# A change to a kernel

A Trainium2 kernel in Tile. Each change is traced through the code before it is run; then its result is given, and at the end why.

## The inputs

From the reference program:

~~~python
D_MODEL = 2048
BATCH = 1
SEQ = 512
DEPTH = 1
D_MIX = D_MODEL
D_RNN = D_MIX // 2
RNN_BLOCKS = 16
RNN_BLOCK = D_RNN // RNN_BLOCKS
CONV_WIDTH = 4
LRU_C = 8.0
MLA_HEADS = 8
QK_NOPE = 128
QK_ROPE = 64
V_HEAD = 128
D_ATT = MLA_HEADS * V_HEAD
Q_LORA = 512
KV_LORA = 512
ROPE_THETA = 10000.0
Q_BLOCK = 128
EPS = 1e-6
IN_SPLITS = (D_RNN, D_RNN, Q_LORA, KV_LORA, QK_ROPE, D_ATT)
D_IN = D_RNN + D_RNN + Q_LORA + KV_LORA + QK_ROPE + D_ATT
ADA_SCALE = 0.5
PLE_DIM = 256
A_HEADS = 16
A_KV_GROUPS = 4
A_REP = A_HEADS // A_KV_GROUPS
HEAD_DIM = 64
A_WIDTH = A_HEADS * HEAD_DIM
A_KV_WIDTH = A_KV_GROUPS * HEAD_DIM
CMP_LEN = 32
CMP_STRIDE = 16
CMP_RATIO = CMP_LEN // CMP_STRIDE
SEL_BLOCK = 64
SEL_TOP_N = 16
WINDOW = 512
FORCE_BONUS = 1000.0
B_WIDTH = D_MODEL // 2
B_GROUPS = 8
B_GROUP_DIM = B_WIDTH // B_GROUPS
B_CHUNK = 128
N_BRANCHES = 2
NEG = -1e30
IN_WIDTH = int(sum(IN_SPLITS_2))
SPLIT_IDX = [int(c) for c in np.cumsum(IN_SPLITS_2)[:-1]]
def setup_inputs(seed=0):
    out = dict(first_inputs(seed))
    for name, value in second_inputs(seed + 1).items():
        if name != "x":
            out[name + "_2"] = value
    return out
def setup_inputs(seed=0):
    import zlib
    import numpy as np
    out = dict(_drawn_inputs(seed))
    spreads = {}
    factors = {'b_ada': 5.397,
     'conv_b': 8.0,
     'b_rg_a': 64.0,
     'b_rg_x': 58.193,
     'q_a_norm': 8.0,
     'w_uq': 3.67,
     'kv_a_norm': 8.0,
     'q_norm_nope': 8.0,
     'q_norm_rope': 8.0,
     'k_norm_nope': 8.0,
     'k_norm_rope': 8.0,
     'norm_g_2': 2.845,
     'cmp_pe_k_2': 8.0,
     'cmp_w1_k_2': 4.585,
     'cmp_w2_k_2': 4.825,
     'cmp_pe_v_2': 28.473,
     'ln_v_g_2': 8.0,
     'ln_v_b_2': 32.836,
     'sgu_b_2': 6.259}
    for name, (base, spread) in spreads.items():
        noise = np.random.default_rng([zlib.crc32(name.encode()), seed]).standard_normal(out[name].shape)
        drawn = base * np.exp(spread * noise) if base else spread * noise
        out[name] = __import__('jax').numpy.asarray(drawn.astype(out[name].dtype))
    for name, factor in factors.items():
        out[name] = (out[name] * factor).astype(out[name].dtype)
    return out
~~~

## The kernel

This version passes the check below. Parts that the changes do not touch are left out, as marked.

~~~python
from contextlib import ExitStack
import numpy as np
import concourse.bass as bass
import concourse.tile as tile
from concourse import mybir
F32 = mybir.dt.float32
F32R = mybir.dt.float32r
I32 = mybir.dt.int32
AF = mybir.ActivationFunctionType
OP = mybir.AluOpType
AX = mybir.AxisListType
S = 512
D = 2048
TB = S // 128
KT = D // 128
EPS = 1e-6
# ... lines 17 to 27 left out
GATEN = 0
# ... lines 29 to 33 left out
def consts():
# ... lines 35 to 40 left out
    end = np.arange(32) * 16 + 31
    ok = (t >= end[None, None, :]) & (np.arange(32) < 31)
# ... lines 43 to 46 left out
    hi = ((slope.view(np.uint32) + np.uint32(0x800)) & np.uint32(0xFFFFF000)).view(np.float32)
    lo = slope - hi
# ... lines 49 to 52 left out
    for o, n, pos in ((512, 512, np.arange(S)), (1024, 128, np.tile(end, 4))):
# ... lines 54 to 56 left out
    r[0::2, 1152:1168] = hi
    r[1::2, 1152:1168] = lo
    return {"cst": c, "rws": r}
ROWS = (("b_ada", 48), ("conv_w", 32), ("conv_b", 8), ("b_rg_a", 8), ("b_rg_x", 8), ("lam", 8), ("qa", 4), ("kva", 4),
        ("qnn", 1), ("knn", 1), ("normg", 16), ("pe_k", 16), ("pe_v", 16))
WHERE = {}
NCOL = 0
for _n, _c in ROWS:
    WHERE[_n] = NCOL
    NCOL += _c
PARTS = {0: ((0, 2, 2), (2, 8, 1), (8, 16, 1)), 8: ((0, 2, 2), (2, 8, 1), (8, 16, 1)), 16: ((0, 4, 2), (4, 8, 2), (8, 16, 1))}
# ... lines 68 to 74 stand in the diff
    def cut(ks, c0, c1, n):
        return [(k0, k1, (c, c + n)) for c in range(c0, c1, n) for k0, k1 in ks]
    w_in = [(0, 2, (0, 256)), (0, 2, (1024, 1280))]
    w_in += [(2 * g, 2 * g + 2, (0, 256), (1024, 1280)) for g in range(1, 8)]
    w_in += [(k0, k1, (c0 + j * 128, c0 + (j + n) * 128))
             for m0, c0 in SEGS for k0, k1, n in PARTS[m0] for j in range(0, 8, n) if m0 + j not in EARLY]
# ... lines 81 to 88 stand in the diff
        "w_up_b_2": cut(rows(8, 8), 0, D, 128), "w_out_2": cut(rows(KT, 8), 0, D, 128),
        "w_ple_2": cut(rows(2, 2), 0, D, 512), "w_ple_gate_2": gate}
BLOCKS = blocks()
AT = {}
for _n, _bs in BLOCKS.items():
    _o = 0
    for _b in _bs:
        AT[_n, _b] = _o
        _o += (_b[1] - _b[0]) * 128 * sum(c1 - c0 for c0, c1 in _b[2:])
def pack(w, bs):
    w = w.reshape(-1, 128, w.shape[-1])
    return np.concatenate([np.concatenate([w[k0:k1, :, c0:c1] for c0, c1 in cs], 2).transpose(1, 0, 2).reshape(-1)
                           for k0, k1, *cs in bs])
def layout(inputs):
# ... lines 103 to 106 left out
    rows = np.concatenate([a.pop(names[n]).reshape(c, 128) for n, c in ROWS])
    a["cols"] = rows.T
    a["xT"] = a.pop("x")[0].T
    a["pT"] = a.pop("p_2")[0, 0].T
    a["pos"] = a.pop("positions")[0].reshape(TB, 128).T
# ... lines 112 to 115 left out
    w = a.pop("w_ada")[0].reshape(128, 16, 3, D)
# ... lines 117 to 120 left out
class Clock:
    def __init__(self):
        self.t = dict(PE=0.0, V=0.0, A=0.0, G=0.0, Q=0.0, pipe=0.0)
        self.ready = {}
        self.cold = 0.0
# ... lines 126 to 139 left out
    def dma(self, eng, out, in_):
        t = max(self.t[eng], self.ready.get(in_.tensor.name, 0.0))
        self.t[eng] = t + (0.6 if eng != "G" else 1.0)
        n = 4.0 * np.prod(out.shape)
        self.t["pipe"] = max(self.t["pipe"], t + 0.6) + n / 360e3
        self.ready[out.tensor.name] = self.t["pipe"] + 2.0
    def known(self, a):
        return self.ready.get(a.tensor.name, 0.0)
class Sides:
    def __init__(self, clock, width):
        self.clock, self.width = clock, width
        self.active, self.queue = [], []
    def enqueue(self, g):
        self.queue.append(g)
    def spawn(self, g, wide=False):
        self.active.append([g, wide, (), 0.0])
    def late(self, e):
        return max([self.clock.known(a) for a in e[2]], default=0.0)
    def advance(self, e):
        try:
            r = next(e[0]) or ()
# ... lines 161 to 165 left out
    def admit(self):
        wide = sum(1 for e in self.active if e[1])
        while self.queue and wide < self.width:
            self.spawn(self.queue.pop(0), True)
            wide += 1
    def pump(self):
        self.admit()
        t = self.clock.t
# ... lines 174 to 178 left out
                    break
                if e not in self.active or max(t["V"], t["A"]) > t["PE"] + BACKLOG:
                    break
                if self.late(e) > t["PE"] + SLACK + e[3]:
                    break
                self.advance(e)
    def until(self, done):
        while not done():
            self.advance(min(self.active, key=self.late))
    def drain(self):
        self.admit()
# ... lines 190 to 197 stand in the diff
    V, A, T, G, Q = nc.vector, nc.scalar, nc.tensor, nc.gpsimd, nc.sync
    cp = ctx.enter_context(tc.tile_pool(name="cp", bufs=1))
    mp = ctx.enter_context(tc.tile_pool(name="mp", bufs=28))
    sp = ctx.enter_context(tc.tile_pool(name="sp", bufs=NSLOT))
    wp = ctx.enter_context(tc.tile_pool(name="wp", bufs=NW))
    pp = ctx.enter_context(tc.tile_pool(name="pp", bufs=8, space=bass.MemoryType.PSUM))
    dp = ctx.enter_context(tc.tile_pool(name="dp", bufs=1, space=bass.MemoryType.DRAM))
    clock = Clock()
    def slot(shape, name, dt=F32):
        return sp.tile(shape, dt, name=name, tag="s", padded_shape=None)
    def wslot(shape, name, dt=F32):
        return wp.tile(shape, dt, name=name, tag="w")
    def bank(name="ps", shape=(128, 512)):
        return pp.tile(list(shape), F32, name=name, tag="p")
    def small(name, n=16):
        return mp.tile([128, n], F32, name=name, tag="m")
    def dram(name, shape=(128, 512)):
        return dp.tile(list(shape), F32, name=name, tag=name)
    def f(ap):
        return ap.bitcast(F32)
    def size(a):
        return float(np.prod(a.shape[1:]))
# ... lines 220 to 223 left out
    def tt(o, a, b, op):
        V.tensor_tensor(o, a, b, op=op)
        clock.note("V", 0.07 + size(o) * 1.04e-3, [o], [a, b])
    def gtt(o, a, b, op):
        G.tensor_tensor(o, a, b, op=op)
        clock.note("G", 0.16 + size(o) * 2.08e-3, [o], [a, b])
    def ts(o, a, s1, s2, op0, op1=None):
        if op1 is None:
            V.tensor_scalar(o, a, s1, None, op0=op0)
        else:
            V.tensor_scalar(o, a, s1, s2, op0=op0, op1=op1)
        clock.note("V", 0.07 + per_lane(s1, s2) + size(o) * (1.04e-3 if psum(a) else 0.52e-3), [o], [a, s1, s2])
    def vcopy(o, a):
        V.tensor_copy(o, a)
        clock.note("V", 0.07 + size(o) * (1.04e-3 if psum(a) else 0.52e-3), [o], [a])
    def stt(o, a, s, b, op0, op1, **k):
        V.scalar_tensor_tensor(o, a, s, b, op0=op0, op1=op1, **k)
        clock.note("V", 0.07 + per_lane(s) + size(o) * 1.04e-3, [o, *k.values()], [a, s, b])
    def reduce(o, a, op, **k):
        V.tensor_reduce(o, a, AX.X, op, **k)
        clock.note("V", 0.07 + size(a) * 1.04e-3, [o], [a])
    def recip(o, a):
        V.reciprocal(o, a)
        clock.note("V", 0.07 + size(o) * 8e-3, [o], [a])
    def act(o, a, fn=AF.Identity, **k):
        A.activation(o, a, fn, **k)
        n = sum(isinstance(x, bass.AP) for x in k.values())
        clock.note("A", (0.05 if psum(a) else 0.095) + 0.093 * n + size(a) * 0.835e-3,
                   [o] + ([k["accum_out"]] if "accum_out" in k else []), [a, *k.values()])
    def mm(o, l, r, start, stop_):
        T.matmul(o, l, r, start=start, stop=stop_)
        clock.note("PE", max(0.107, size(r) * (0.419e-3 if r.dtype == F32R else 1.67e-3)), [o], [l, r])
    def tr(o, a, i):
        T.transpose(o, a, i)
        clock.note("PE", 0.112, [o], [a])
    def dma(q, o, a):
        {"Q": Q, "A": A, "G": G}[q].dma_start(o, a)
        clock.dma(q, o, a)
    def split(src, hi, lo, scale=None):
        if scale is None:
            act(hi, src, AF.Copy)
            tt(lo, src, f(hi), OP.subtract)
        else:
            act(hi, src, AF.Identity, scale=scale)
            stt(lo, src, scale, f(hi), OP.mult, OP.subtract)
    def mm3(o, lh, ll, rh, rl, start=False, stop_=False):
        mm(o, lh, rh, start, False)
        mm(o, lh, rl, False, False)
        mm(o, ll, rh, False, stop_)
# ... lines 273 to 285 left out
        for _ in range(3):
# ... lines 287 to 320 left out
    sides = Sides(clock, WIDTH)
    spine = []
    def block(w, k0, k1, *cols):
        n = sum(c1 - c0 for c0, c1 in cols)
        o = AT[w, (k0, k1, *cols)]
        return I[w][o:o + 128 * (k1 - k0) * n].rearrange("(p k n) -> p k n", p=128, n=n)
    pTh, pTl = [], []
    stores = []
    ple_d = [[dram(f"ple{b}_{c}") for c in range(4)] for b in range(TB)]
# ... lines 330 to 352 left out
    def ple_unit(c):
        def mmf(hi, lo):
            for b in range(TB):
                ps = bank("pple")
                t = slice(b * 128, (b + 1) * 128)
                for kk in range(2):
                    mm3(ps, pTh[kk][:, t], pTl[kk][:, t], hi[:, kk, :], lo[:, kk, :], kk == 0, kk == 1)
                squares((XK + (KT,) * 16)[4 * c + b])
                o = slot([128, 512], "pleo")
                act(o, ps, AF.Copy)
                stores.append((ple_d[b][c], o))
                first_group(4 * c + b - RB)
                yield
# ... lines 366 to 374 left out
    def row_rsqrt(ssum, name, keep_cols=None, flag=None):
        ps = bank("pn" + name)
# ... lines 377 to 381 left out
        ms = small("ms" + name)
# ... lines 383 to 399 left out
    def x_stats():
        acc = [slot([128, 512], "xacc") for _ in range(2)]
# ... lines 402 to 436 left out
        ps = bank("pada")
# ... lines 438 to 440 left out
    def ada_group(g):
        acc = bank("pmod")
        a = slot([128, 512], "aacc")
        a3 = a.rearrange("p (s n) -> p s n", s=2)
        for k0 in range(0, 16, 4):
            ws = [(k, ada_raw.pop((g, k))) for k in range(k0, k0 + 4)]
# ... lines 447 to 471 left out
        ps = ada_sum(a, range(4))
# ... lines 473 to 500 left out
    def ada_gate():
        ws = {}
# ... lines 503 to 512 left out
        def sums(c, a):
# ... lines 514 to 536 left out
    def early_unit(g, js=(0, 1)):
        def mmf(hi, lo):
# ... lines 539 to 555 left out
    def part_unit(k0, k1, n, m0, c0):
        def mmf(hi, lo):
            for j in range(n):
                ps = bank("pp1")
                for k in range(k0, k1):
                    s = slice(j * 128, (j + 1) * 128)
                    mm3(ps, hi[:, k - k0, s], lo[:, k - k0, s], hh[k], hl[k], k == k0, k == k1 - 1)
                    yield
                m = m0 + j
                if k0 == 0:
                    acc1[m] = slot([128, 512], f"acc{m}")
                    act(acc1[m], ps, AF.Copy)
                else:
                    tt(acc1[m], ps, acc1[m], OP.add)
                yield
# ... lines 571 to 585 left out
    def rg_prep():
        for nm, w in (("a", I["w_rg_a"][0]), ("x", I["w_rg_x"][0])):
            for half in range(2):
                t = slot([128, 4, 128], f"bd{nm}{half}")
                V.memset(t, 0.0)
                for s in range(2):
                    src = w[half * 8:(half + 1) * 8].rearrange("(m s) i j -> s i m j", s=2)[s]
# ... lines 593 to 601 left out
        act(e, z, AF.Exp, scale=-1.0)
# ... lines 603 to 615 left out
    def rg(i, xr, gr):
# ... lines 617 to 627 left out
        xh, xl = slot([128, 512], "xch", F32R), slot([128, 512], "xcl", F32R)
# ... lines 629 to 637 left out
        act(la, pr, AF.Tanh, scale=0.5, bias=rgc[:, i:i + 1])
        act(ti, pi, AF.Tanh, scale=0.5, bias=rgc[:, 8 + i:9 + i])
# ... lines 640 to 644 left out
        act(e2, la, AF.Exp, scale=2.0)
        act(a, la, AF.Exp)
        yield
        act(la, la, AF.Tanh, scale=-1.0)
        tg = slot([128, 512], "tg")
        act(tg, gr, AF.Tanh, scale=0.5)
# ... lines 651 to 655 left out
        act(e2, e2, AF.Sqrt, scale=1.0 / 16)
# ... lines 657 to 668 left out
    kl0, kl1, _ = PARTS[0][-1]
    def last_unit(m, c0, after, pre=None):
        def mmf(hi, lo):
            ps = bank("pp1")
            for k in range(kl0, kl1):
                mm3(ps, hi[:, k - kl0, :], lo[:, k - kl0, :], hh[k], hl[k], k == kl0, k == kl1 - 1)
                yield
            a = acc1.pop(m)
            tt(a, ps, a, OP.add)
            after(a)
            yield
# ... lines 680 to 683 left out
        def fn(a):
            keep["xr", i] = a
        return fn
    def after_gr(i):
        def fn(a):
            rg_start(i, keep.pop(("xr", i)), a)
        return fn
    def after_ga(h):
        def fn(a):
            sides.spawn(ga_gen(h, a))
# ... lines 694 to 697 left out
        act(t, x, AF.Tanh, scale=0.5)
# ... lines 699 to 705 left out
    for n, c in enumerate(ORDER):
        pre = start_last if n == GATEN else None
# ... lines 708 to 712 left out
    def panel_units(w, cols, lh, ll, nk, kper, after, pre=None, whole=False):
# ... lines 714 to 717 left out
        def mk(u):
            def mmf(hi, lo):
                if u == 0:
                    st["ps"] = [bank("ppan") for _ in range(TB)]
                for b in range(TB):
                    t = slice(b * 128, (b + 1) * 128)
                    for kk in range(kper):
                        k = u * kper + kk
                        mm3(st["ps"][b][:, :n], lh[k][:, t], ll[k][:, t], hi[:, kk, :], lo[:, kk, :],
                            k == 0, k == nk - 1)
                        yield
                    if u == nk // kper - 1:
                        after(b, st["ps"][b])
                        yield
            return Unit(block(w, u * kper, (u + 1) * kper, *cols), (kper, n), mmf, pre=pre if u == 0 else None)
        return [mk(u) for u in range(nk // kper)]
    def whole_units(w, cols, lh, ll, nk, n, kper, after, pre):
        ws = {}
        nu = nk // kper
        def mk(u):
            def mmf(hi, lo):
                ws[u] = (hi, lo)
                if u < nu - 1:
                    return
                for b in range(TB):
                    ps = bank("ppan")[:, :n]
                    for k in range(nk):
                        h, l = ws[k // kper]
                        mm3(ps, lh[k][:, b * 128:(b + 1) * 128], ll[k][:, b * 128:(b + 1) * 128],
                            h[:, k % kper, :], l[:, k % kper, :], k == 0, k == nk - 1)
                        yield
                    after(b, ps)
                    yield
            return Unit(block(w, u * kper, (u + 1) * kper, *cols), (kper, n), mmf,
                        pre=pre if u == 0 else None, hold=nu if u == nu - 1 else 0, half=kper * n <= 512)
# ... lines 753 to 771 left out
    for kind, o, c0, n, kper in (("q", 0, 2048, 512, 2), ("k", 0, 2560, 256, 4), ("k", 256, 2816, 320, 2)):
# ... lines 773 to 776 left out
    def rope_tables():
# ... lines 778 to 780 left out
        for j, nm in enumerate(("q_norm_rope", "k_norm_rope")):
            src = I[nm]
            dma("G", rg_[:, j, :], bass.AP(tensor=src.tensor, offset=src.offset, ap=[[0, 128], [1, 64]]))
# ... lines 784 to 812 left out
    def rope(x, n, gain):
        o = slot([128, TB, n, 64], "ropeo")
        t = slot([128, 2, TB, n, 32], "ropet")
        x3 = x.rearrange("p b n d -> p (b n) d")
# ... lines 817 to 819 left out
        x1, x2 = x[:, :, :, 0:32], x[:, :, :, 32:64]
# ... lines 821 to 829 left out
    def mla_prep(kind):
        src, g = (qc, "qa") if kind == "q" else (kvc, "kva")
        ss = small("mss")
        junk = slot([128, 512], "junk2")
        yield [src[b] for b in range(TB)]
# ... lines 835 to 850 left out
        for kk in range(4):
# ... lines 852 to 866 left out
        ps = bank("pkr")
# ... lines 868 to 875 left out
    def attend(score, scale, gate, v, po, vd, first, last):
# ... lines 877 to 897 left out
        def expo(X, ps, sm):
            p = slot([128, 512], "P")
            for j, b, s in segs_(X, ps):
                act(p[:, s], ps[:, s], AF.Exp, bias=sm[:, 4 * j:4 * j + 1], scale=scale,
                    accum_out=sm[:, 4 * j + 1:4 * j + 2])
# ... lines 903 to 912 left out
        ps = [sc(XS[0]), sc(XS[1]), None]
# ... lines 914 to 921 left out
        ps[2] = sc(XS[2])
# ... lines 923 to 971 left out
        def fn(b, ps):
            if b == 0:
                qn[hp] = {("q", 0): slot([128, TB, 128], "qn"), ("q", 1): slot([128, TB, 128], "qn"),
                          "r": slot([128, TB, 2, 64], "qr")}
            t = qn[hp]
            p2 = ps[:, :384].rearrange("p (h c) -> p h c", h=2)
            act(t["q", 0][:, b, :], p2[:, 0, 0:128], AF.Copy)
            vcopy(t["q", 1][:, b, :], p2[:, 1, 0:128])
            act(t["r"][:, b], p2[:, :, 128:192], AF.Copy)
            if b == TB - 1:
                sides.spawn(mla_q(hp, t))
# ... lines 983 to 1018 left out
        ps = bank("pqT")
# ... lines 1020 to 1023 left out
        act(h, ps, AF.Identity, scale=col(g))
# ... lines 1025 to 1027 left out
    def mla_q(hp, t):
# ... lines 1029 to 1034 left out
        x3 = t["r"].rearrange("p b n d -> p (b n) d")
# ... lines 1036 to 1042 left out
        ps = bank("pqr")
# ... lines 1044 to 1109 left out
    def out_r(m):
        def pre():
# ... lines 1112 to 1115 left out
        def mmf(hi, lo):
            ps = bank("po1")
            for k in range(8):
                mm3(ps, hi[:, k, :], lo[:, k, :], yrh[k], yrl[k], k == 0, k == 7)
                yield
            x = blk.pop(m)
            stt(x, ps, modT[:, 32 + m:33 + m], x, OP.mult, OP.add)
            dma("G", x1p_d[m], x)
            yield
# ... lines 1125 to 1130 left out
    def out_a(m):
        def pre():
            if m == 0:
                sides.drain()
# ... lines 1135 to 1138 left out
        def mmf(hi, lo):
            ps = bank("po1")
            for k in range(8):
                mm3(ps, hi[:, k, :], lo[:, k, :], yah[k], yal[k], k == 0, k == 7)
                yield
            x1 = blk.pop(("p", m))
            stt(x1, ps, modT[:, 32 + m:33 + m], x1, OP.mult, OP.add)
            dma("G", x1_d[m], x1)
            h2h[m], h2l[m] = slot([128, 512], f"h2h{m}", F32R), slot([128, 512], f"h2l{m}", F32R)
            split(x1, h2h[m], h2l[m], cols[:, WHERE["normg"] + m:WHERE["normg"] + m + 1])
            sides.spawn(sq_gen(m, x1))
            yield
        return Unit(block("w_out", 8, 16, (m * 128, (m + 1) * 128)), (8, 128), mmf, pre=pre)
    def sq_gen(m, x1):
        if m == 0:
            act(sqa["acc"], x1, AF.Square)
        else:
            sq = slot([128, 512], "sq1")
            act(sq, x1, AF.Square)
            yield [sq]
            tt(sqa["acc"], sqa["acc"], sq, OP.add)
        if m == KT - 1:
            yield [sqa["acc"]]
            yield from row_rsqrt(sqa["acc"], "2", rs2)
        yield
    rs2 = cp.tile([128, TB], F32, name="rs2")
    def need(kind):
        return lambda: sides.until(lambda: cT[kind][1][3] is not None)
    fill = [out_r(m) for m in range(KT)]
    nf = 0
    for hp, n in enumerate(FILL):
        spine += fill[nf:nf + n]
        nf += n
        if hp < 4:
            spine += panel_units("w_uq", ((hp * 384, hp * 384 + 384),), *cT["q"], 4, 2, after_q(hp), need("q"), True)
            spine += panel_units("w_ukv", ((hp * 512, hp * 512 + 512),), *cT["k"], 4, 2, after_kv(hp), need("k"), True)
    spine += [out_a(m) for m in range(KT)]
    w2 = "w_in_2"
    def bcast(src, n, off=0):
        return bass.AP(tensor=src.tensor, offset=src.offset + off, ap=[[0, 128], [1, n]])
    def ch_units(w, c0, n, after, pre=None, kt=KT, rhs=None):
        st = {}
        rh, rl = rhs or (h2h, h2l)
        def mk(u):
            def mmf(hi, lo):
                if u == 0:
                    st["ps"] = bank("pch")
                ps = st["ps"][:n]
                for kk in range(8):
                    k = u * 8 + kk
                    mm3(ps, hi[:, kk, :], lo[:, kk, :], rh[k], rl[k], k == 0, k == kt - 1)
                    yield
                if u == kt // 8 - 1:
                    after(ps)
                    yield
            return Unit(block(w, u * 8, u * 8 + 8, (c0, c0 + n)), (8, n), mmf, pre=pre if u == 0 else None)
        return [mk(u) for u in range(kt // 8)]
    def normed(ps, name, n=128, scale=None):
        x = slot([n, 512], name)
        if scale is None:
            tt(x, ps, R_["2"][:n], OP.mult)
        else:
            stt(x, ps, scale, R_["2"][:n], OP.mult, OP.mult)
        return x
    vx = {}
    sv_d = [dram(f"sv{i}") for i in range(8)]
    ob_d = [dram(f"ob{i}") for i in range(8)]
# ... lines 1206 to 1212 stand in the diff
        act(q, x, AF.Square)
        yield [q]
        ts(q, q, 0.044715, 1.0, OP.mult, OP.add)
        tt(q, q, x, OP.mult)
        yield [q]
        act(q, q, AF.Tanh, scale=c1)
        yield [q]
        stt(x, q, 1.0, x, OP.add, OP.mult, **k)
    def after_v(i):
        def fn(b, ps):
            if i == 0 and b == 0:
                vx["sum"] = small("lnsum")
                vx["left"] = 2 * TB
            o = 0
            for c0, c1 in VGL[i]:
                if c0 < 4656:
                    ts(gates[:, b, :], ps[:, o:o + c1 - c0], rs2[:, b:b + 1], 0.5, OP.mult, OP.mult)
                    if b == TB - 1:
                        sides.spawn(gl_gen())
                    continue
                while c0 < c1:
                    c, j = divmod(c0 - 4656, 512)
                    n = min(512 - j, c1 - c0)
                    if j == 0:
                        vx[b, c] = slot([128, 512], "vx")
                    act(vx[b, c][:, j:j + n], ps[:, o:o + n], AF.Identity, scale=rs2[:, b:b + 1])
                    o, c0 = o + n, c0 + n
                    if j + n == 512:
                        sides.spawn(v_gelu(b, c))
        return fn
    gates = cp.tile([128, TB, 48], F32, name="gates")
    def gl_gen():
        g2 = gates.rearrange("p b c -> p (b c)")
        yield [g2]
        act(g2, g2, AF.Tanh)
        yield [g2]
        ts(g2, g2, 0.5, 0.5, OP.mult, OP.add)
    def v_gelu(b, c):
        sm = vx["sum"]
        yield from gelu2_gen(vx[b, c], accum_out=sm[:, 2 * b + c:2 * b + c + 1])
        vx["left"] -= 1
        if not vx["left"]:
            sides.spawn(sgu())
# ... lines 1256 to 1258 left out
    def sgu_load():
        for half in range(2):
            w = vx["w", half] = slot([128, 4, 128], "sguw")
            dma("G", w, I["sgu_w_2"][0, half * 4:(half + 1) * 4].rearrange("g t s -> t g s"))
            sides.spawn(sgu_mask(w))
            for nm, src in (("g", "ln_v_g_2"), ("b", "ln_v_b_2")):
                t = vx[nm, half] = slot([128, 512], "ln")
                dma("G", t, bcast(I[src], 512, half * 512))
            t = vx["s", half] = slot([128, 4, 128], "sgub")
            dma("G", t, bcast(I["sgu_b_2"], 512, half * 512).rearrange("p (g t) -> p g t", g=4))
    def sgu():
        sm = vx["sum"]
        mu = small("lnmu")
        tt(mu[:, 0:4], sm[:, 0:8:2], sm[:, 1:8:2], OP.add)
        ts(mu[:, 0:4], mu[:, 0:4], -1.0 / 1024, None, OP.mult)
        yield
        for b in range(TB):
            for c in range(2):
                ts(vx[b, c], vx[b, c], mu[:, b:b + 1], None, OP.add)
# ... lines 1278 to 1298 left out
        for half in range(2):
# ... lines 1300 to 1304 left out
            ws = [slot([128, 2, 2, 128], "wT", F32R) for _ in range(2)]
# ... lines 1306 to 1340 left out
        for t, src in ((rowt, I["rws"][:, 0:512]), (rsc, I["rws"][:, 1152:1168]), (k, I["rws"][:, 512:1024]),
                       (c, I["rws"][:, 1024:1152])):
# ... lines 1343 to 1353 left out
        def fn(ps):
            kc_[kind, t] = normed(ps, "cT")
            if t == 1:
                sides.spawn(compress(kind))
        return fn
    def compress(kind):
# ... lines 1360 to 1366 left out
        for half in range(2):
# ... lines 1368 to 1373 left out
        for g in range(4):
            e = slot([128, 264], "E")
            V.memset(e[:, 256:264], 0.0)
            src = kc_[kind, g // 2][(g % 2) * 64:(g % 2 + 1) * 64]
# ... lines 1378 to 1386 left out
        for q in range(4):
            w = slot([128, 4, 128], "w1s", F32R)
            src = w1r[q // 2][:, (q % 2) * 4:(q % 2) * 4 + 4, :]
# ... lines 1390 to 1420 left out
        act(th, hs, AF.Tanh, scale=0.5)
# ... lines 1422 to 1449 left out
    for kind, c0 in (("k", 1024), ("v", 1280)):
# ... lines 1451 to 1455 left out
        def fn(ps):
            sides.spawn(k_gen(gp, br, normed(ps, "kT")))
# ... lines 1458 to 1472 left out
        for n, rows, src in (("zA", 128, cmp_t["kA"]), ("zB", 128, cmp_t["kB"])):
# ... lines 1474 to 1480 left out
        def fn(ps):
            sides.spawn(v_gen(gp, br, normed(ps, "vT")))
# ... lines 1483 to 1485 left out
        ps = bank("pvT")
# ... lines 1487 to 1498 left out
        def fn(ps):
            qT[t] = normed(ps, "qT", scale=0.125)
        return fn
    def after_za(t):
        def fn(ps):
            zA[t] = normed(ps, "za")
            sides.spawn(silu2_gen(zA[t]))
        return fn
    def start_heads(gp):
        def fn():
            if gp:
                sides.drain()
            while len(vS) < 2 * gp + 2 or len(kA) < 4 * gp + 4 or "v" not in cmp_t or "kA" not in cmp_t:
                sides.advance(min(sides.active, key=sides.late))
            put_kB(gp)
            heads = {h: nsa_head(h) for h in range(8 * gp, 8 * gp + 8)}
            groups_ = {g: nsa_group(g) for g in (2 * gp, 2 * gp + 1)}
            a, b = groups_
            for x in (groups_[a], heads[4 * a], heads[4 * a + 1], groups_[b], *(heads[h] for h in range(4 * a + 2, 4 * a + 8))):
                sides.enqueue(x)
# ... lines 1519 to 1535 left out
        ps = bank("pcs")
# ... lines 1537 to 1545 left out
        ps = bank("pcS")
# ... lines 1547 to 1636 left out
        def fn(ps):
            uzt[i] = normed(ps, "u")
            sides.spawn(gelu2_gen(uzt[i]))
            sv = slot([128, 512], "svl")
            dma("G", sv, sv_d[i])
            uzt["sv", i] = sv
        return fn
    def after_zb(i):
        def fn(ps):
            sides.spawn(ob_gen(i, normed(ps, "zb")))
# ... lines 1647 to 1657 left out
        def fn(ps):
            sides.spawn(mg_gen(m, normed(ps, "mg")))
        return fn
    def mg_gen(m, x):
        yield [x]
        act(x, x, AF.Tanh, scale=0.5)
        dma("G", sg_d[m], x)
        done["sg"].append(m)
    spine += gp_units(0)
    for i in range(8):
        spine += ch_units(w2, 3632 + i * 128, 128, after_u(i), start_heads(0) if i == 0 else None)
        spine += ch_units(w2, 5680 + i * 128, 128, after_zb(i))
    spine += gp_units(1)
    def load_up_late():
        sides.spawn(load_up())
    for m in range(32):
        spine += ch_units(w2, 6704 + m * 128, 128, after_mg(m), {0: start_heads(1), UPM: load_up_late}.get(m))
    oah, oal, obh, obl = ([None] * 8 for _ in range(4))
    mgh, mgl = [None] * KT, [None] * KT
    sg = {}
    def load_up():
        raw = {}
        lst = [(ob_d, obh, obl, i) for i in range(8)] + [(oa_d, oah, oal, i) for i in range(8)]
        def load(n):
            if n < len(lst):
                raw[n] = slot([128, 512], "oin")
                dma("G", raw[n], lst[n][0][lst[n][3]])
        while len(done["ob"]) < 8:
# ... lines 1686 to 1688 left out
        for n, (_, oh, ol, i) in enumerate(lst):
            while n + 3 < 16 and n + 3 >= 8 and lst[n + 3][3] not in done["oa"]:
                yield
            x = raw.pop(n)
# ... lines 1693 to 1696 left out
            tt(l, x, f(h), OP.subtract)
            oh[i], ol[i] = h, l
            load(n + 3)
    order = [(j, m) for n in range(KT + UPB) for j, m in ((1, n), (0, n - UPB)) if 0 <= m < KT]
    def load_sg(n):
        if n < len(order):
            j, m = order[n]
            sides.until(lambda: 16 * j + m in done["sg"])
            sg[j, m] = slot([128, 512], "sgl")
            dma("G", sg[j, m], sg_d[16 * j + m])
    def up_pre(n):
        def fn():
            if n == 0:
                load_sg(0)
                load_sg(1)
            load_sg(n + 2)
            j, m = order[n]
            if m == 0:
                ls = obl if j else oal
                sides.until(lambda: all(x is not None for x in ls))
        return fn
    def after_up(j, m):
        def fn(ps):
            t = sg[j, m]
            stt(t, t, 1.0, ps, OP.add, OP.mult)
            if j == 0:
                tt(t, t, sg.pop((1, m)), OP.add)
                mgh[m], mgl[m] = slot([128, 512], f"mgh{m}", F32R), slot([128, 512], f"mgl{m}", F32R)
                split(sg.pop((0, m)), mgh[m], mgl[m], 0.5)
        return fn
# ... lines 1727 to 1752 stand in the diff
        ps = bank("px2")
        for b in range(TB):
            tr(ps[:, b * 128:(b + 1) * 128], x[:, b * 128:(b + 1) * 128], ident)
        o = slot([128, TB, 128], "x2o")
# ... lines 1757 to 1827 stand in the diff
        ts(y.bitcast(I32), y.bitcast(I32), -1.0, float(0x5F3759DF), OP.mult, OP.add)
        ts(h, x, -0.5, None, OP.mult)
        for _ in range(3):
# ... lines 1831 to 1839 stand in the diff
    def fetch(upto):
        while issued["dma"] < len(spine):
            u = spine[issued["dma"]]
            if issued["dma"] >= upto + (8 if u.half else 0) or not u.half and issued["live"] >= NW:
                return
            u.raw = space(u)([128, *u.shape], "wraw")
            dma("Q", u.raw, u.src)
            issued["dma"] += 1
            issued["live"] += not u.half
    def split_next():
        u = spine[issued["split"]]
        u.hi, u.lo = space(u)([128, *u.shape], "whi", F32R), space(u)([128, *u.shape], "wlo", F32R)
# ... lines 1852 to 1857 stand in the diff
        issued["split"] += 1
        issued["live"] += not u.half
    def ahead(force, more=True):
        i = issued["i"]
        while force and issued["split"] <= i and issued["split"] < len(spine):
            fetch(issued["split"] + 1)
            split_next()
        if not more:
            return
        fetch(i + LD)
        while issued["split"] < issued["dma"]:
            u = spine[issued["split"]]
            t = clock.t
            if hh[0] is None and issued["split"] > 3 or (issued["split"] >= i + LS + (8 if u.half else 0) or not u.half and issued["live"] >= NW or
                    clock.known(u.raw) > t["PE"] + AHEAD or max(t["V"], t["A"]) > t["PE"] + LATE):
                break
            split_next()
    def begin():
        ple_prep()
        ada_spread()
        fetch(2)
        x_load(0, XF)
        fetch(4)
        x_load(XF, KT)
        ada_dma(16)
        fetch(6)
        sides.spawn(x_stats())
        ada["x"] = sides.active[-1]
        sides.spawn(ada_all())
        ada["gen"] = sides.active[-1]
# ... lines 1888 to 1898 stand in the diff
                sides.pump()
        issued["live"] -= 0 if u.half else 2 * u.hold
        u.hi = u.lo = None
    sides.drain()
    prev = None
    for ins in list(nc.cur_bb.bb.instructions):
        if prev is not None:
            tc.add_manual_dep(ins, prev.name, mybir.DependencyInfo(
                mybir.DependencyClass.NoSync, mybir.DependencyReason.SCHED_ONLY), reason="order")
        prev = ins
def build(nc, arrays):
    I = {}
    for name, a in arrays.items():
        I[name] = nc.dram_tensor(f"in_{name}_dram", a.shape, mybir.dt.from_np(a.dtype), kind="ExternalInput").ap()
    out = nc.dram_tensor("out_0_dram", (1, S, D), F32, kind="ExternalOutput").ap()
    with tile.TileContext(nc) as tc, ExitStack() as ctx:
        emit(ctx, tc, I, out)
def kernel(**inputs):
    import concourse.bacc as bacc
    from concourse.bass_utils import run_bass_kernel_spmd
# ... lines 1919 to 1923 left out
~~~

## The check

Each version is built for the chip and then run in the instruction-level simulator with its race detector on. The run must end, and the outputs must be finite and agree with the reference within bounds. A version can fail by a data race, a semaphore race, a deadlock, NaN or inf, wrong values, a read of memory that it has not written, or a refusal by the build. The simulator fills memory that was never written with NaN and refuses most reads of bytes that still belong to an earlier tile. Tile gives a tile its slot at its first write; tiles of one tag take their slots in the order in which the code first writes them, while other ready work may be reordered; a deadlock over slots is found when the kernel is built. The race detector takes semaphore waits and drains, with what follows from them, as order. Queue order serves between TensorE's matmuls and transposes, except in the row-tile case below; on another engine it does not order a compute instruction's write after an earlier compute instruction's read, whatever the distance. It also counts as data races, when nothing orders them, two engines on one PSUM bank and 32-partition quadrant, reads included; two matmuls from different row tiles of one tiling mode into one bank and quadrant; and two Pool instructions in which different Q7 cores both read or both write the same 16 partitions, the cores being counted from each operand's start partition. A wait on an engine's compute instruction covers its earlier compute instructions. Most reads of SBUF or PSUM bytes last written under another tensor's name are refused, padding included.

## Change 1, to the kernel above

~~~diff
--- before.py
+++ after.py
@@ -68,7 +68,8 @@
 SEGS = ((0, 0), (8, 1024), (16, 3136))
 EARLY = (0, 1, 8, 9)
 VGL = (((4656, 5016),), ((5016, 5376),), ((5376, 5680), (2560, 2608)))
-GATES = ((0, 512), (512, 512), (1024, 512), (1536, 256), (1792, 256))
+THIN = True
+SUMS = 150
 def blocks():
     def rows(nk, kper):
         return [(k, k + kper) for k in range(0, nk, kper)]
@@ -81,8 +82,7 @@
     w_in += cut(rows(KT, 2), 2048, 2560, 512) + cut(rows(KT, 4), 2560, 2816, 256) + cut(rows(KT, 2), 2816, 3136, 320)
     w_in2 = [b for c0, c1 in ((0, 2560), (2608, 4656), (5680, 10800)) for b in cut(rows(KT, 8), c0, c1, 128)]
     w_in2 += [(k0, k1, *cs) for cs in VGL for k0, k1 in rows(KT, 2)]
-    gate = [b for i, (c0, n) in enumerate(GATES)
-            for b in cut(rows(KT, (512 if i == len(GATES) - 1 else 1024) // n), c0, c0 + n, n)]
+    gate = cut(rows(KT, 2), 0, D, 512)
     return {
         "w_in": w_in, "w_uq": cut(rows(4, 2), 0, 1536, 384), "w_ukv": cut(rows(4, 2), 0, 2048, 512),
         "w_out": cut(rows(KT, 8), 0, D, 128), "w_in_2": w_in2, "w_up_a_2": cut(rows(8, 8), 0, D, 128),
@@ -190,8 +190,9 @@
         while self.active:
             self.advance(min(self.active, key=self.late))
 class Unit:
-    def __init__(self, src, shape, mm, pre=None, hold=1, half=False):
+    def __init__(self, src, shape, mm, pre=None, hold=1, half=False, thin=False):
         self.src, self.shape, self.mm, self.pre, self.hold, self.half = src, shape, mm, pre, hold, half
+        self.thin = thin
         self.raw = self.hi = self.lo = None
 def emit(ctx, tc, I, out):
     nc = tc.nc
@@ -1206,7 +1207,7 @@
     oa_d = [dram(f"oa{i}") for i in range(8)]
     sg_d = [dram(f"sg{i}") for i in range(32)]
     c1 = 0.7978845608028654
-    done = {"oa": [], "ob": [], "sg": []}
+    done = {"oa": [], "ob": [], "sg": [], "x2": 0}
     def gelu2_gen(x, **k):
         q = slot(list(x.shape), "gq")
         yield [x]
@@ -1727,26 +1728,28 @@
     for n, (j, m) in enumerate(order):
         spine += ch_units("w_up_b_2" if j else "w_up_a_2", m * 128, 128, after_up(j, m), up_pre(n), 8,
                           (obh, obl) if j else (oah, oal))
-    x2h, x2l = [None] * KT, [None] * KT
     x2_d = dram("x2t", (128, TB, D))
+    x2r, F = {}, {}
+    O2 = [m for k in range(8) for m in (k, k + 8)]
     xl = {}
-    def load_x1(m):
-        if m < KT:
+    def load_x1(n):
+        if n < KT:
+            m = O2[n]
             xl[m] = slot([128, 512], "x1l")
             dma("G", xl[m], x1_d[m])
-    def out2_pre(m):
+    def out2_pre(n):
         def fn():
-            if m == 0:
+            if n == 0:
                 load_x1(0)
-            load_x1(m + 1)
+            load_x1(n + 1)
         return fn
     def after_o2(m):
         def fn(ps):
-            x = xl.pop(m)
+            x = x2r[m] = xl.pop(m)
             tt(x, ps, x, OP.add)
-            x2h[m], x2l[m] = slot([128, 512], f"x2h{m}", F32R), slot([128, 512], f"x2l{m}", F32R)
-            split(x, x2h[m], x2l[m])
             sides.spawn(x2_gen(m, x))
+            if m >= 8:
+                sides.spawn(early_forms(m - 8))
         return fn
     def x2_gen(m, x):
         yield [x]
@@ -1757,71 +1760,226 @@
         yield [ps]
         act(o, ps.rearrange("p (b n) -> p b n", b=TB), AF.Copy)
         dma("G", x2_d[:, :, m * 128:(m + 1) * 128], o)
-    for m in range(KT):
-        spine += ch_units("w_out_2", m * 128, 128, after_o2(m), out2_pre(m), KT, (mgh, mgl))
-    ssq = cp.tile([128, TB, 8], F32, name="ssq")
-    x3 = {}
-    pl_ = {}
-    def gate_load(i):
-        if i >= len(GATES):
-            return
-        c0, n = GATES[i]
-        for b in range(TB):
-            if c0 % 512 == 0:
-                x3[b, c0 // 512] = slot([128, 512], "x3")
-            p = slot([128, n], "plel")
-            dma("G", p, ple_d[b][c0 // 512][:, c0 % 512:c0 % 512 + n])
-            dma("G", x3[b, c0 // 512][:, c0 % 512:c0 % 512 + n], x2_d[:, b, c0:c0 + n])
-            pl_[i, b] = p
-    def gate_pre(i):
+        done["x2"] += 1
+    def quarters(k):
+        a, c = x2r[k], x2r[k + 8]
+        return a[:, 0:256], c[:, 0:256], a[:, 256:512], c[:, 256:512]
+    def form(q, k, x):
+        t = F[q, k] = slot([128, 2, 256], "F" + q, F32R)
+        act(t[:, 0], x, AF.Copy)
+        yield [t]
+        tt(t[:, 1], x, f(t[:, 0]), OP.subtract)
+    def early_forms(k):
+        x11, _, x21, x22 = quarters(k)
+        yield [x22]
+        yield from form("1", k, x11)
+        s = slot([128, 2, 256], "fs")
+        tt(s[:, 0], x11, x21, OP.subtract)
+        tt(s[:, 1], s[:, 0], x22, OP.add)
+        yield [s]
+        yield from form("7", k, s[:, 0])
+        yield from form("6", k, s[:, 1])
+    def late_forms():
+        for k in range(8):
+            yield
+            yield from form("2", k, quarters(k)[1])
+        for k in range(8):
+            x11, x12, x21, x22 = quarters(k)
+            yield
+            s = slot([128, 2, 256], "fs")
+            tt(s[:, 0], x21, x22, OP.subtract)
+            yield [s]
+            yield from form("5", k, s[:, 0])
+            tt(s[:, 1], x12, x11, OP.subtract)
+            tt(s[:, 1], s[:, 1], s[:, 0], OP.add)
+            yield [s]
+            yield from form("3", k, s[:, 1])
+            x2r.pop(k)
+        for k in range(8):
+            yield
+            yield from form("4", k, x2r[k + 8][:, 256:512])
+            x2r.pop(k + 8)
+    for n, m in enumerate(O2):
+        spine += ch_units("w_out_2", m * 128, 128, after_o2(m), out2_pre(n), KT, (mgh, mgl))
+    PROD = ("1", "7", "6", "2", "5", "3", "4")
+    PAIRS = (0, 1)
+    ws_d = {(p, n, u): dram(f"ws{p}{n}{u}", (128, 1024)) for p in PAIRS for n in ("x1", "x2", "x3", "y1") for u in range(4)}
+    def wblock(p, i, j, u):
+        k, c = 8 * i + 2 * u, (2 * p + j) * 512
+        return block("w_ple_gate_2", k, k + 2, (c, c + 512))
+    def wsums():
+        for p in PAIRS:
+            for step in range(8):
+                for u in range(4):
+                    d = {n: ws_d[p, n, u].rearrange("p (k n) -> p k n", k=2) for n in ("x1", "x2", "x3", "y1")}
+                    o, a = ((d["x1"], wblock(p, 0, 0, u)), (d["y1"], wblock(p, 1, 1, u)), (d["x1"], wblock(p, 0, 1, u)),
+                            (d["y1"], wblock(p, 0, 1, u)), (d["x2"], d["x1"]), (d["x2"], wblock(p, 1, 1, u)),
+                            (d["x3"], d["x2"]), (d["x3"], wblock(p, 1, 0, u)))[step]
+                    if step in (2, 3, 5, 7):
+                        G.dma_start(o, a, accum_op=OP.add, max_dma_last_dim=4096)
+                        clock.dma("G", o, a)
+                    else:
+                        dma("G", o, a)
+                    yield
+    def wsrc(p, q, u):
+        if q in "123":
+            return wblock(p, *{"1": (0, 0), "2": (1, 0), "3": (1, 1)}[q], u)
+        return ws_d[p, {"7": "y1", "6": "x2", "5": "x1", "4": "x3"}[q], u].rearrange("p (k n) -> p k n", k=2)
+    ssq = cp.tile([128, TB, 4], F32, name="ssq")
+    x3, pl_, acc, tmp, part = {}, {}, {}, {}, {}
+    def gate_load(b, c):
+        x3[b, c] = slot([128, 512], "x3")
+        pl_[b, c] = slot([128, 512], "plel")
+        dma("G", pl_[b, c], ple_d[b][c])
+        dma("G", x3[b, c], x2_d[:, b, c * 512:(c + 1) * 512])
+    def gated(b, c, src, s=slice(0, 512), end=False):
+        x = x3[b, c][:, s]
+        t = slot([128, 512], "tgate")[:, s]
+        act(t, src, AF.Tanh, scale=0.5)
+        stt(t, t, 1.0, pl_[b, c][:, s], OP.add, OP.mult)
+        stt(x, t, 0.5, x, OP.mult, OP.add)
+        o = ssq[:, b, c:c + 1]
+        if end:
+            o = small("sqe")[:, 0:1]
+            stt(t, x, 1.0, x, OP.mult, OP.mult, accum_out=o)
+        else:
+            act(t, x, AF.Square, accum_out=o)
+        return o
+    def scaled(b, c):
+        x = x3[b, c]
+        tt(x, x, pl_["fg", c], OP.mult)
+    def after_prod(p, q, j):
+        c = 2 * p
+        ps = acc[q, j] if q == "7" else acc.pop((q, j))
+        if q == "1":
+            t = tmp["1", j] = slot([128, 512], "q1")
+            act(t, ps, AF.Copy)
+        elif q == "6":
+            w = tmp["w", j] = slot([128, 512], "wq")
+            tt(w, ps, tmp["1", j], OP.subtract)
+        elif q == "2":
+            t = tmp.pop(("1", j))
+            tt(t, ps, t, OP.add)
+            gated(j, c, t)
+        elif q == "5":
+            e, t, w, p7 = slot([128, 512], "eq"), slot([128, 512], "c22"), tmp["w", j], acc.pop(("7", j))
+            tmp["e", j] = e
+            tt(e, ps, w, OP.add)
+            tt(t, e, p7, OP.subtract)
+            tt(w, p7, w, OP.subtract)
+            gated(2 + j, c + 1, t)
+        elif q == "3":
+            t = tmp.pop(("e", j))
+            tt(t, ps, t, OP.add)
+            gated(j, c + 1, t)
+        elif q == "4":
+            t = tmp.pop(("w", j))
+            tt(t, ps, t, OP.add)
+            gated(2 + j, c, t)
+        if p == 1:
+            if q in "253":
+                b, cc_ = {"2": (j, c), "5": (2 + j, c + 1), "3": (j, c + 1)}[q]
+                scaled(b, cc_)
+            if q == "3":
+                sides.spawn(finish(j, ()))
+            if q == "5":
+                sides.spawn(part_gen(2 + j))
+    OUT = {"2": (0, 0), "5": (2, 1), "3": (0, 1), "4": (2, 0)}
+    def prod_pre(p, q, u):
         def fn():
-            if i == 0:
-                sides.drain()
+            if p == 0:
+                sides.until(lambda: (q, 2 * u + 1) in F)
+            if u:
+                return
+            if p == 0 and q == "1":
+                for _ in sums_:
+                    pass
+                sides.spawn(late_forms())
+            if p == 1 and q == "1":
                 for c in range(4):
-                    t = slot([128, 512], "fg")
+                    t = pl_["fg", c] = slot([128, 512], "fg")
                     dma("G", t, bcast(I["final_g_2"], 512, c * 512))
-                    pl_["fg", c] = t
-            gate_load(i)
+            if p == 1 and q in "762":
+                for b, c in {"7": ((0, 0), (1, 0)), "6": ((2, 1), (3, 1), (0, 1)), "2": ((1, 1), (2, 0), (3, 0))}[q]:
+                    scaled(b, c)
+            if q in OUT:
+                sides.until(lambda: done["x2"] == KT)
+                b, c = OUT[q]
+                for j in range(2):
+                    gate_load(b + j, 2 * p + c)
         return fn
-    last = len(GATES) - 1
-    part = {}
-    def after_gate(i):
-        def fn(b, ps):
-            c0, n = GATES[i]
-            t = slot([128, n], "tgate")
-            act(t, ps[:, :n], AF.Tanh, scale=0.5)
-            x = x3[b, c0 // 512][:, c0 % 512:c0 % 512 + n]
-            fg = pl_["fg", c0 // 512][:, c0 % 512:c0 % 512 + n]
-            stt(t, t, 1.0, pl_[i, b], OP.add, OP.mult)
-            stt(x, t, 0.5, x, OP.mult, OP.add)
-            if i < last:
-                act(t, x, AF.Square, accum_out=ssq[:, b, i:i + 1])
-                tt(x, x, fg, OP.mult)
-                if i == last - 1:
-                    sides.spawn(part_gen(b))
-                return
-            stt(t, x, 1.0, x, OP.mult, OP.mult, accum_out=ssq[:, b, i:i + 1])
-            sides.spawn(finish(b, x, fg))
-        return fn
+    def prod_units(p, q):
+        last_ = p == 1 and q == "4"
+        held = {}
+        def mk(u):
+            def mmf(hi, lo):
+                if last_:
+                    held[u] = (hi, lo)
+                    if u == 3:
+                        yield from last_product(held)
+                    return
+                for j in range(2):
+                    if u == 0:
+                        acc[q, j] = bank("pg" + q)
+                    ps = acc[q, j]
+                    t = slice(j * 128, (j + 1) * 128)
+                    for kk in range(2):
+                        w = F[q, 2 * u + kk]
+                        mm3(ps, w[:, 0, t], w[:, 1, t], hi[:, kk, :], lo[:, kk, :], u == 0 and kk == 0,
+                            u == 3 and kk == 1)
+                        yield
+                    if u == 3:
+                        after_prod(p, q, j)
+                        yield
+                if p == 1:
+                    for kk in range(2):
+                        F.pop((q, 2 * u + kk))
+            return Unit(wsrc(p, q, u), (2, 512), mmf, pre=prod_pre(p, q, u),
+                        hold=(4 if u == 3 else 0) if last_ else 1, thin=THIN and p == 0 and u % 2 == 1)
+        return [mk(u) for u in range(4)]
+    def last_product(ws):
+        for j in range(2):
+            t = slice(j * 128, (j + 1) * 128)
+            sums = []
+            for s in (slice(0, 512),) if j == 0 else (slice(0, 256), slice(256, 512)):
+                ps = bank("pg4")[:, s]
+                for k in range(8):
+                    hi, lo = ws[k // 2]
+                    w = F["4", k]
+                    mm3(ps, w[:, 0, t], w[:, 1, t], hi[:, k % 2, s], lo[:, k % 2, s], k == 0, k == 7)
+                    yield
+                x = tmp["w", j][:, s]
+                tt(x, ps, x, OP.add)
+                sums.append(gated(2 + j, 2, x, s, s.stop == 512))
+            sides.spawn(finish(2 + j, sums))
+            yield
     def part_gen(b):
         yield [ssq]
         p = part[b] = small("part")
-        reduce(p[:, 0:1], ssq[:, b, :last], OP.add)
+        tt(p[:, 0:1], ssq[:, b, 0:1], ssq[:, b, 1:2], OP.add)
+        tt(p[:, 0:1], p[:, 0:1], ssq[:, b, 3:4], OP.add)
         ts(p[:, 0:1], p[:, 0:1], 1.0 / D, EPS, OP.mult, OP.add)
-    def finish(b, x, fg):
+    def finish(b, sums):
         yield
-        ms = part[b]
-        stt(ms[:, 0:1], ssq[:, b, last:last + 1], 1.0 / D, ms[:, 0:1], OP.mult, OP.add)
+        if sums:
+            ms = part[b]
+            for o in sums:
+                stt(ms[:, 0:1], o, 1.0 / D, ms[:, 0:1], OP.mult, OP.add)
+        else:
+            ms = part[b] = small("part")
+            reduce(ms[:, 0:1], ssq[:, b, :], OP.add)
+            ts(ms[:, 0:1], ms[:, 0:1], 1.0 / D, EPS, OP.mult, OP.add)
         r = rsqrt1(ms)
         yield
-        stt(x, x, r, fg, OP.mult, OP.mult)
-        for c in range(4):
-            y = x3[b, c] if c < 3 else x3[b, c][:, :GATES[last][0] - 1536]
-            if c < 2:
+        for n, c in enumerate((2, 3, 1, 0)):
+            y = x3[b, c]
+            if sums and c == 2:
+                stt(y, y, r, pl_["fg", c], OP.mult, OP.mult)
+            elif n < 3:
                 act(y, y, AF.Identity, scale=r)
             else:
                 ts(y, y, r, None, OP.mult)
-            dma("QAQG"[c], out[0, b * 128:(b + 1) * 128, c * 512:(c + 1) * 512], x3[b, c])
+            dma("QAQG"[n], out[0, b * 128:(b + 1) * 128, c * 512:(c + 1) * 512], y)
     def rsqrt1(ms):
         x, h, y, t = (ms[:, j:j + 1] for j in range(4))
         ts(y.bitcast(I32), x.bitcast(I32), 1, None, OP.logical_shift_right)
@@ -1831,9 +1989,9 @@
             stt(t, y, h, y, OP.mult, OP.mult)
             stt(y, t, 1.5, y, OP.add, OP.mult)
         return y
-    for i, (c0, n) in enumerate(GATES):
-        spine += panel_units("w_ple_gate_2", ((c0, c0 + n),), x2h, x2l, KT, (512 if i == last else 1024) // n, after_gate(i),
-                             gate_pre(i), i == last)
+    for p in PAIRS:
+        for q in PROD:
+            spine += prod_units(p, q)
     issued = {"dma": 0, "split": 0, "live": 0, "i": 0}
     def space(u):
         return slot if u.half else wslot
@@ -1852,6 +2010,11 @@
         if issued["split"] in GSPLIT:
             act(u.hi, u.raw, AF.Copy)
             gtt(u.lo, u.raw, f(u.hi), OP.subtract)
+        elif u.thin:
+            act(u.hi, u.raw, AF.Copy)
+            act(u.lo, f(u.hi), AF.Copy, scale=-1.0)
+            G.dma_start(u.lo, u.raw, accum_op=OP.add, max_dma_last_dim=4096)
+            clock.dma("G", u.lo, u.raw)
         else:
             split(u.raw, u.hi, u.lo)
         u.raw = None
@@ -1888,11 +2051,14 @@
         split_next()
         split_next()
     begin()
+    sums_ = wsums()
     for i, u in enumerate(spine):
         issued["i"] = i
         if u.pre:
             u.pre()
         ahead(True)
+        if i >= SUMS and i % 2 == 0:
+            next(sums_, None)
         for _ in u.mm(u.hi, u.lo):
             ahead(False)
             if i > 1:
~~~

### Trace

1. Hunks in order.
- H1: `GATES` goes; `THIN = True`, `SUMS = 150` come in.
- H2: `gate = cut(rows(KT, 2), 0, D, 512)`: blocks of 2 k-tiles × 512 columns.
- H3: `Unit` gains `thin`.
- H4: `done["x2"]` counter.
- H5: `x2h/x2l` go; `out2` units run in order `O2`; `x2r` keeps the x tiles (tag "s"); `early_forms` is spawned.
- H6: forms `F` ([128,2,256] F32R, tag "s"), DRAM `ws_d`, `wsums` with accumulating DMAs on G, seven products per pair in banks "p", `ssq` [128,4,4], new `finish`.
- H7: the spine takes `prod_units`.
- H8: the thin branch of `split_next` writes `u.lo` with an accumulating G DMA.
- H9: `sums_` is advanced from unit 150.

2. Block keys. `wblock` asks for `(k, k+2, (c, c+512))` with k = 8i+2u in 0..14 and c = (2p+j)·512 in 0..1536. All are produced by H2.

3. Algebra. Write A for the token × k quarters (A11=x11, A12=x12, A21=x21, A22=x22) and B_ij = `wblock(p,i,j,u)`.
- x1 = B11+B12, y1 = B22+B12, x2 = x1+B22, x3 = x2+B21.
- P1=A11B11, P7=(A11−A21)(B12+B22), P6=(A11−A21+A22)x2, P2=A12B21, P5=(A21−A22)x1, P3=(A12−A11+A21−A22)B22, P4=A22·x3.
- C11 = P1+P2, sent to `gated(j, c)`. Correct.
- w = P6−P1; e = P5+w = A11B12+(A11−A21+A22)B22; e+P3 = A11B12+A12B22 = C12. Correct.
- e−P7 = A21B12+A22B22 = C22, sent to block 2+j, column c+1. Correct.
- P7−w = −A22B12−A22B22+A21B11−A22B11; adding P4 leaves A21B11+A22B21 = C21. Correct.
The formulas agree with the reference product.

4. `scaled` coverage at p=1. `prod_pre` scales the eight p=0 tiles (columns 0, 1) once each. `after_prod` scales (j,2), (2+j,3), (j,3). Tiles (2,2), (3,2) get `fg` in `finish` under `sums and c == 2`. Each tile is scaled after its `Square`, and exactly once.

5. `ssq` reads. `finish(j, ())` follows q="3" of p=1; `ssq[:, j, 0..3]` were written by (p0,"2"), (p0,"3"), (p1,"2"), (p1,"3"). `part_gen(2+j)` reads columns 0, 1, 3, written by (p0,"4"), (p0,"5"), (p1,"5"). For j=0 the last product has `end` true and returns `sqe`. For j=1 the first half writes `ssq[:,3,2]` and the second returns `sqe`; both are in `sums`. Can `part[b]` be missing in `finish`? `part_gen` is spawned eight units earlier and needs two advances, and `finish` starts with a `yield`; the pump's inner lines are left out. No unwritten read shows.

6. Forms. `until((q, 2u+1) in F)` returns once `F[q,k]` is assigned, after the `act` on `t[:, 0]` but at `yield [t]`, before the `tt` that writes `t[:, 1]`. Can `mm3` then read `w[:, 1, t]` unwritten? For u=0, kk=0 reads `F[q,0]`. In `late_forms` form 0 is complete before form 1 starts. For "1", "7", "6" the generators are separate per k, but run during the out2 units. At kk=1 the read of `F[q,2u+1][:,1]` has one `sides.pump()` between it and the wait. Whether the pump advances that generator depends on the `BACKLOG` and `SLACK` tests and on lines 174 to 178, which are left out. The exposed cases are `F["6",7]` from the last `early_forms` and the late forms. If the pump declines, the matmul is traced before the write and reads unwritten bytes (G). This is possible, not shown certain.

7. `wsums` ordering. Steps on one `ws_d` tensor (copy, add, then copy to x2) are DMAs on the same named tensor, so Tile orders write-after-write and read-after-write with completion waits. The Trainium skill, "DMA: Bandwidth & Descriptors", states that accumulate needs GpSimd; these use `G`. Source and destination are both F32. The steps that write a `ws_d` tensor must be traced before a `fetch` reads it; there are 64 in all. They advance every second unit from i=150, so they finish by i≈276. Units after the `uzt` loop alone number 64+32+32 plus `gp_units(1)`, with 32 more in that loop, and the units before them (75 for `w_in`, 48 for the `w_out` and MLA group, 24 for VGL) put the products beyond 300. A `fetch` lookahead of `LD` does not reach an unwritten `ws_d`.

8. Thin branch. `u.lo` is `space(u)([128, *u.shape], "wlo", F32R)`; `u.raw` is F32. With p=0 and u=1,3 it runs for 14 units, unless the index is in `GSPLIT`.
- `act(u.lo, f(u.hi), AF.Copy, scale=-1.0)` writes −hi, already representable.
- `G.dma_start(u.lo, u.raw, accum_op=OP.add, ...)` adds raw, so lo = raw − hi.
- The same page says a float32r destination always casts and that cast and accumulate are each SWDGE only. Both are on G, so the engine is legal.
- Is cast together with accumulate legal, and does a matmul accept an F32R operand last written by an accumulating DMA? The Trainium skill does not say. Apart from this DMA, the printed writes into F32R tiles are by `act`, `tt`, `stt` and `gtt`; any other DMA writes into them are in left-out lines. This stays open as a refusal (H).
- Ordering: act → DMA → matmul on `u.lo` and the read of `u.raw` are tile dependencies. `raw` is released after the DMA, while `live` accounting is the same as in `split`.

9. PSUM. Live banks: two for P7 held through "6", "2", "5", plus two for the running product and at most two being drained: 6 of 8. `tt(t, e, p7, ...)` and `tt(w, p7, w, ...)` each have one PSUM input. In `last_product` each half takes its own `bank`, with `start` at k==0. Each group opens its own bank, so no bits are shared.

10. Slots of tag "s". Each form is 2 KiB per partition, the slot size. At peak: 56 forms, 16 `x3`, `plel`, 4 `fg`, temporaries; earlier 16 `x2r` + 24 forms + 32 `mgh/mgl` during out2. The old code held 32 `x2h/x2l` + 32 `mg` + 16 `x3`. `NSLOT` is left out, so no total can be compared. p=0 ends with 56 forms + 8 `x3` + 4 `fg`, about 70, near the old peak of about 64 to 66 during out2; new out2 peak is about 72 less released tiles. A slot deadlock (D) is possible. `hold=4` on the last unit keeps 8 wide slots against an unseen `NW`.

11. Precision. The sums enlarge operands by up to 4 terms, but hi/lo splitting keeps near-fp32 accuracy; cancellation is mild.

12. Weighing. No fault is certain on the printed lines. The open points, by order met: a build refusal of the casting accumulate into F32R (step 8), a slot deadlock (step 10), an early read of `F[...][:, 1]` (step 6). The riskiest new access is `G.dma_start(u.lo, u.raw, accum_op=OP.add, ...)`; it is on the engine that both cast and accumulate require, and the preceding `act(u.lo, ...)` writes its destination first. The forecast is a pass, with refusal the likeliest alternative.

Verdict before the run: it passes the check (chance of passing: 52 in 100).

### Result

The version read memory that it had not written, or went out of bounds.

~~~text
RuntimeError: Attempt to read data for sbuf tensor F5_19743 (id: 2931) accessed memory that's potentially conflicting with
  - x1l_18039 (line 208, 
~~~

## Trying a fix

Step 6 found it: `F5_19743`, a `form` tile, is read in `[:, 1]` before its `tt`; those bytes last held `x1l_18039`, whose line 208 the cut message gives. `F` must name only finished tiles, and `prod_pre` must await both `kk`, since early generators are separate.

~~~diff
--- before.py
+++ after.py
@@ -1766,8 +1766,9 @@
         return a[:, 0:256], c[:, 0:256], a[:, 256:512], c[:, 256:512]
     def form(q, k, x):
-        t = F[q, k] = slot([128, 2, 256], "F" + q, F32R)
+        t = slot([128, 2, 256], "F" + q, F32R)
         act(t[:, 0], x, AF.Copy)
         yield [t]
         tt(t[:, 1], x, f(t[:, 0]), OP.subtract)
+        F[q, k] = t
     def early_forms(k):
         x11, _, x21, x22 = quarters(k)
@@ -1889,5 +1890,5 @@
         def fn():
             if p == 0:
-                sides.until(lambda: (q, 2 * u + 1) in F)
+                sides.until(lambda: (q, 2 * u) in F and (q, 2 * u + 1) in F)
             if u:
                 return
~~~

Both halves are now written in trace order before `F` holds the tile, and every product unit of the first pair waits for its two tiles; the second pair reuses them. No tile or bank is added. The longer wait advances side generators earlier, which can reorder first writes in tag "s" and expose a slot deadlock. A race or wrong values beyond the stopped read could also have been hidden. A pass is more likely than either. Chance of passing: 76 in 100.

The patched version passed the check.

The run confirms the cause: with both edits the refused read is gone and no deadlock or wrong value shows; it was not run on a chip. The patch cures the fault and gives up only the early end of a wait. No run tested the hunk in `prod_pre` alone; for forms from `late_forms` its added test is redundant, as even k comes first. No other printed wait tests an entry set before its tile's last write; the lines that fill `cT`, `vS`, `kA` and `cmp_t` are left out.

## Why change 1 failed

The deciding rule comes from the code and the message, not a skill page: a dictionary entry tested as "ready" must be set only after every write that its readers need is traced, or with no `yield` between it and those writes. A chip would be harmed too (not run): the matmul takes stale bytes as the low term. The old kernel's `split(x, x2h[m], x2l[m])` wrote both halves with no `yield` between.

The trace in hindsight. Step 6 named the mechanism, then closed with "This is possible, not shown certain"; step 12 listed it last by order met and named the refusal, which rested on a builder rule that it had left open, as the likeliest failure; the deadlock rested on an unseen `NSLOT`. Its forecast needed the pump to stay ahead of 28 such waits at p=0 (7 products × 4 units), 16 of them on `late_forms` (products "2", "5", "3", "4"), and it never costed this. Step 6 also listed the exposed cases too narrowly: the last `early_forms` makes `F["1",7]` and `F["7",7]` through the same `form`, and the products read them sooner than `F["6",7]`. It also passed over the even tile `F[q, 2u]`, which the wait leaves out and which for the early forms comes from a separate generator, with the remark that those run during the out2 units.

The printed clock allowed an estimate. A unit takes 12 × 0.2145 = 2.57 µs on PE. The "5"/"3" loop needs five `tt` of 0.336 µs per k, 3.36 µs per two k on V, before weight splits. `late_forms` is spawned 16 units before product "5", so this rate alone does not prove a lag; but if the pump has not run far enough ahead by then, V falls behind there, `until` forces the form and the `BACKLOG` test may then block the pump.

The refusal of step 8 and the deadlock of step 10 did not occur: the patched version keeps those lines, and builds and simulates. Step 10's own terms, 56 + 8 + 4, add to 68. Its peak of 56 forms beside 16 `x3` tiles cannot occur: the second pair's products are the last to read the forms, and all forms but those of "4" have their last reads traced before the last `x3` tiles are loaded.

To carry over. When a generator both registers a tile in a dictionary and yields before the tile's last write, check every `until(... in ...)` wait on that dictionary. A read that is safe only if a cost-driven pump happens to advance the generator is unprotected, and ranks above suspicions that no printed rule supports.
